# A change to a kernel

A Trainium2 kernel in Tile for eight cores. Each change is traced through the code before it is run; then its result is given, and at the end why.

## The inputs

From the reference program:

~~~python
D_MODEL = 1024
BATCH = 1
SEQ = 256
DEPTH = 1
MEM_LEN = 256
W_A = D_MODEL
A_CONV = 3
W_B = D_MODEL
B_CONV = 31
X_HEADS = 4
X_HEAD_DIM = D_MODEL // X_HEADS
W_X = X_HEADS * X_HEAD_DIM
N_BRANCH = 3
N_IN = 3 * W_A + 2 * W_B + W_X + N_BRANCH * D_MODEL
SPLITS = [W_A, 2 * W_A, 3 * W_A, 3 * W_A + 2 * W_B, 3 * W_A + 2 * W_B + W_X]
N_GROUPS = 4
EXPERTS_PER_GROUP = 8
N_EXPERTS = N_GROUPS * EXPERTS_PER_GROUP
TOP_K_IN_GROUP = 2
D_FF_EXPERT = D_MODEL // 2
EPS = 1e-6
kernel_name = "hybrid_gated_conv_xattn_hmoe"
_drawn_inputs = setup_float32
def setup_float32(seed: int = 0) -> dict:
    key = jax.random.key(0)
    ks = jax.random.split(key, 26)
    f32 = jnp.float32
    nrm = lambda k, shape, scale: jax.random.normal(k, shape, f32) * scale
    L, D = DEPTH, D_MODEL
    return {
        "x": nrm(ks[0], (BATCH, SEQ, D), 1.0),
        "mem": nrm(ks[1], (BATCH, MEM_LEN, D), 1.0),
        "mix_norm_g": 1.0 + nrm(ks[2], (L, D), 0.02),
        "mem_norm_g": 1.0 + nrm(ks[3], (L, D), 0.02),
        "w_in": nrm(ks[4], (L, D, N_IN), D ** -0.5),
        "b_gate": nrm(ks[5], (L, N_BRANCH * D), 0.02),
        "conv_a_w": nrm(ks[6], (L, A_CONV, W_A), A_CONV ** -0.5),
        "w_out_a": nrm(ks[7], (L, W_A, D), W_A ** -0.5),
        "b_glu": nrm(ks[8], (L, 2 * W_B), 0.02),
        "conv_b_w": nrm(ks[9], (L, B_CONV, W_B), B_CONV ** -0.5),
        "conv_b_b": nrm(ks[10], (L, W_B), 0.02),
        "ln_b_g": 1.0 + nrm(ks[11], (L, W_B), 0.02),
        "ln_b_b": nrm(ks[12], (L, W_B), 0.02),
        "w_out_b": nrm(ks[13], (L, W_B, D), W_B ** -0.5),
        "b_out_b": nrm(ks[14], (L, D), 0.02),
        "w_kv": nrm(ks[15], (L, D, 2 * W_X), D ** -0.5),
        "w_out_x": nrm(ks[16], (L, W_X, D), W_X ** -0.5),
        "w_o": nrm(ks[17], (L, D, D), D ** -0.5),
        "ffn_norm_g": 1.0 + nrm(ks[18], (L, D), 0.02),
        "w_group": nrm(ks[19], (L, D, N_GROUPS), D ** -0.5),
        "b_group": nrm(ks[20], (L, N_GROUPS), 0.01),
        "w_router": nrm(ks[21], (L, D, N_EXPERTS), D ** -0.5),
        "b_router": nrm(ks[22], (L, N_EXPERTS), 0.01),
        "w_gate_up": nrm(ks[23], (L, N_EXPERTS, D, 2 * D_FF_EXPERT), D ** -0.5),
        "w_down": nrm(ks[24], (L, N_EXPERTS, D_FF_EXPERT, D), D_FF_EXPERT ** -0.5),
        "final_norm_g": 1.0 + nrm(ks[25], (D,), 0.02),
    }
def setup_float32(seed=0):
    import zlib
    import numpy as np
    out = dict(_drawn_inputs(seed))
    spreads = {}
    factors = {'mem_norm_g': 8.0,
     'b_gate': 5.542,
     'b_glu': 2.888,
     'conv_b_b': 2.955,
     'ln_b_g': 28.153,
     'ln_b_b': 24.594,
     'b_out_b': 19.254,
     'b_group': 50.04,
     'b_router': 36.1,
     'final_norm_g': 7.851,
     'ffn_norm_g': 6.869}
    for name, (base, spread) in spreads.items():
        noise = np.random.default_rng([zlib.crc32(name.encode()), seed]).standard_normal(out[name].shape)
        drawn = base * np.exp(spread * noise) if base else spread * noise
        out[name] = jnp.asarray(drawn.astype(out[name].dtype))
    for name, factor in factors.items():
        out[name] = (out[name] * factor).astype(out[name].dtype)
    return out
def setup_inputs():
    return {k: jnp.asarray(v).astype(jnp.bfloat16) for k, v in setup_float32(0).items()}
~~~

## The kernel

This version passes the check below. Lines that stand in the diff are not repeated here, as marked.

~~~python
import concourse.bass as bass
from concourse import mybir
from concourse.masks import make_identity, make_upper_triangular
BF = mybir.dt.bfloat16
F16 = mybir.dt.float16
F32 = mybir.dt.float32
ALU = mybir.AluOpType
ACTF = mybir.ActivationFunctionType
AX = mybir.AxisListType
EPS = 1e-6
CAP = 64
BIG = 1e30
NT = 20
def input_shard_spec():
    eight = ("core_a", "core_b", "hbm")
    return {
        "w_gate_up": (None, eight, None, None),
        "w_down": (None, eight, None, None),
        "conv_b_w": (None, None, eight),
        "conv_a_w": (None, None, eight),
        "conv_b_b": (None, eight),
        "ln_b_g": (None, eight),
        "ln_b_b": (None, eight),
        "b_out_b": (None, eight),
        "w_out_a": (None, None, eight),
        "w_out_b": (None, None, eight),
        "w_out_x": (None, None, eight),
        "w_o": (None, None, eight),
        "w_group": (None, eight, None),
        "w_router": (None, eight, None),
    }
def kernel(tc, ins, outs):
    nc = tc.nc
    with (
        tc.sbuf_pool(name="moe", bufs=1) as mp,
        tc.sbuf_pool(name="keep", bufs=1) as kp,
# ... lines 37 to 43 stand in the diff
    out = outs[0]
    G = [list(range(8))]
    V, S, P, T, D = nc.vector, nc.scalar, nc.gpsimd, nc.tensor, nc.sync
    cur = []
    nbank = [0]
    def sb(shape, dt, name, tag=None, bufs=None):
        kw = {"bufs": bufs} if bufs else {}
# ... lines 51 to 57 stand in the diff
    cur.append(first.__enter__())
    raw = sb([128, 4, 1024], BF, "raw")
# ... lines 60 to 75 stand in the diff
    make_identity(nc, idb[:])
    P.dma_start(out=vsB[16:24], in_=rows128("mem_norm_g"))
# ... lines 78 to 84 stand in the diff
    warm = keep([128, 1], F32, "warm")
    S.activation(warm[:], zw[:, 0:1], ACTF.Tanh)
    pid = D.partition_id()
    pidt = T.partition_id()
# ... lines 89 to 109 stand in the diff
    w_av = wload("w_av", wi, c128, 128)
# ... lines 111 to 254 stand in the diff
    S.activation(thg[:], thg[:], ACTF.Tanh, bias=hb[:, 0:1], scale=0.5)
    V.tensor_tensor(vb[:], ps_v[:, 0:256], rB[:], ALU.mult)
    V.tensor_scalar(vb[:], vb[:], col(8), None, ALU.add)
    V.scalar_tensor_tensor(up[:, 30:286], thg[:], 1.0, vb[:], ALU.add, ALU.mult)
    u2 = sb([128, 2, 286], F16, "u2")
    S.copy(u2[:, 0], up[:])
# ... lines 261 to 294 stand in the diff
    st = sb([128, 4], F32, "st")
# ... lines 296 to 323 stand in the diff
    kk = sb([128, 2, 2, 256], F16, "kk")
# ... lines 325 to 336 stand in the diff
    lv = sb([128, 2], F32, "lv")
    V.tensor_tensor(lv[:], sr[:, 0:2], sr[:, 0:2], ALU.mult)
    V.tensor_tensor(lv[:], sr[:, 2:4], lv[:], ALU.subtract)
    V.tensor_scalar(lv[:], lv[:], 0.0, EPS, ALU.max, ALU.add)
    rsq(lv[:])
# ... lines 342 to 375 stand in the diff
    pr = sb([128, 2, 256], F16, "pr")
# ... lines 377 to 406 stand in the diff
        for m in range(2):
# ... lines 408 to 437 stand in the diff
    ps_yx = bank()
    XAv = XA[:].rearrange("p (d th) h (b t) -> p d b h th t", th=2, b=2)
    for h in range(2):
        for d in range(4):
            for b in range(2):
                T.matmul(ps_yx[:, 0:256], w_ox[:, 2 * d + b], XAv[:, d, b, h], start=(h == 0 and d == 0 and b == 0), stop=(h == 1 and d == 3 and b == 1))
    ps_ya = proj(w_oa, [A])
    mx_ = sb([128, 256], F32, "mx_", "k32")
    V.tensor_tensor(mx_[:], ps_yx[:, 0:256], sg[2][:], ALU.mult)
    V.tensor_tensor(mb[:], mb[:], mx_[:], ALU.add)
    ma = sb([128, 256], F32, "ma", "q32")
    V.tensor_tensor(ma[:], ps_ya[:, 0:256], sg[0][:], ALU.mult)
    V.tensor_tensor(ma[:], ma[:], mb[:], ALU.add)
# ... lines 451 to 478 stand in the diff
    ps_l = bank()
# ... lines 480 to 513 stand in the diff
    V.tensor_tensor(
        em[:].rearrange("p a (g e) -> p a g e", g=4),
        lg[:, :, 4:36].rearrange("p a (g e) -> p a g e", g=4),
        pen[:].unsqueeze(3).to_broadcast([128, 2, 4, 8]), ALU.add)
    top = sb([128, 2, 8], F32, "top")
    for a in range(2):
        V.max(top[:, a], em[:, a])
    mask = sb([128, 2, 32], F16, "mask")
    V.tensor_tensor(mask[:], em[:], top[:, :, 1:2].to_broadcast([128, 2, 32]), ALU.is_ge)
    ps_p = bank()
    T.matmul(ps_p[:, 0:32], ut[:], mask[:, 0], start=True, stop=True)
    T.matmul(ps_p[:, 32:64], ut[:], mask[:, 1], start=True, stop=False)
# ... lines 526 to 549 stand in the diff
    wsum = sb([128, 2], F32, "wsum")
    V.tensor_reduce(wsum[:], we[:], AX.X, ALU.add)
    V.tensor_tensor(wsum[:], wsum[:], gs[:], ALU.mult)
    V.reciprocal(wsum[:], wsum[:])
# ... lines 554 to 637 stand in the diff
~~~

## The check

Each version is built for the chip and then run in the instruction-level simulator with its race detector on. The run must end, and the outputs must be finite and agree with the reference within bounds. A version can fail by a data race, a semaphore race, a deadlock, NaN or inf, wrong values, a read of memory that it has not written, or a refusal by the build. The simulator fills memory that was never written with NaN and refuses most reads of bytes that still belong to an earlier tile. Tile gives a tile its slot at its first write; tiles of one tag take their slots in the order in which the code first writes them, while other ready work may be reordered; a deadlock over slots is found when the kernel is built.

## Change 1, to the kernel above

~~~diff
--- before.py
+++ after.py
@@ -37,7 +37,7 @@
         tc.psum_pool(name="ps", bufs=1) as pp,
     ):
         E = mybir.EngineType
-        with tc.manual_schedule(engines={E.PE, E.Activation, E.DVE}):
+        with tc.manual_schedule(engines={E.PE, E.Activation, E.DVE, E.Pool, E.SP}):
             body(tc, ins, outs, mp, kp, pp)
 def body(tc, ins, outs, mp, kp, pp):
     nc = tc.nc
@@ -51,7 +51,7 @@
         return cur[-1].tile(shape, dt, name=name, tag=tag or name, **kw)
     def keep(shape, dt, name):
         return kp.tile(shape, dt, name=name)
-    def bank(tag="mm", bufs=5, dt=F32):
+    def bank(tag="mm", bufs=6, dt=F32):
         nbank[0] += 1
         return pp.tile([128, 512 if dt == F32 else 1024], dt, name=f"b{nbank[0]}", tag=tag, bufs=bufs)
     first = tc.sbuf_pool(name="first", bufs=1)
@@ -60,16 +60,17 @@
     xt, mt = raw[:, 0:2], raw[:, 2:4]
     xs = ins["x"][0].rearrange("(a p) d -> p a d", p=128)
     ms = ins["mem"][0].rearrange("(a p) d -> p a d", p=128)
+    def rows128(nm):
+        return ins[nm][0].rearrange("(j p) -> j p", p=128)
     vsA = sb([8, 128], BF, "vsA")
     vsB = sb([55, 128], BF, "vsB")
     vsC = sb([39, 128], BF, "vsC")
     S.dma_start(out=xt[:, 0], in_=xs[:, 0])
-    S.dma_start(out=xt[:, 1], in_=xs[:, 1])
-    def rows128(nm):
-        return ins[nm][0].rearrange("(j p) -> j p", p=128)
-    D.dma_start(out=vsA[:], in_=rows128("mix_norm_g"))
+    D.dma_start(out=xt[:, 1], in_=xs[:, 1])
+    S.dma_start(out=vsA[:], in_=rows128("mix_norm_g"))
     D.dma_start(out=vsB[24:55], in_=ins["conv_b_w"][0])
-    D.dma_start(out=vsB[0:16], in_=rows128("b_glu"))
+    S.dma_start(out=vsB[0:16], in_=rows128("b_glu"))
+    D.dma_start(out=vsC[12:36], in_=rows128("b_gate"))
     neg = keep([128, 2], F32, "neg")
     P.memset(neg[:], -0.5)
     idb = keep([128, 128], BF, "idb")
@@ -78,7 +79,6 @@
     P.dma_start(out=vsC[0:8], in_=rows128("ffn_norm_g"))
     for i, nm in enumerate(("conv_b_b", "ln_b_g", "ln_b_b", "b_out_b")):
         P.dma_start(out=vsC[8 + i:9 + i], in_=ins[nm][:, :])
-    P.dma_start(out=vsC[12:36], in_=rows128("b_gate"))
     P.dma_start(out=vsC[36:39], in_=ins["conv_a_w"][0])
     zw = keep([128, 512], BF, "zw")
     V.memset(zw[:], 0.0)
@@ -89,21 +89,24 @@
     pidv = V.partition_id()
     wi = ins["w_in"][0].rearrange("(k p) n -> p k n", p=128)
     wkv = ins["w_kv"][0].rearrange("(k p) n -> p k n", p=128)
+    paced = []
+    def ld(o, i):
+        paced.append(D.dma_start(out=o, in_=i))
     def wload(name, src, off, n):
         t = sb([128, 8, n], BF, name)
-        D.dma_start(out=t[:], in_=src[:, :, bass.ds(off, n)])
+        ld(t[:], src[:, :, bass.ds(off, n)])
         return t
     def wload0(name):
         t = sb([128, 8, 128], BF, name)
-        D.dma_start(out=t[:], in_=ins[name][0].rearrange("(k p) n -> p k n", p=128))
+        ld(t[:], ins[name][0].rearrange("(k p) n -> p k n", p=128))
         return t
     c128 = pid * 128
     head = pid // 2
     w_gl = sb([128, 2, 8, 128], BF, "w_gl")
-    D.dma_start(out=w_gl[:, 0], in_=wi[:, :, bass.ds(c128 + 4096, 128)])
-    D.dma_start(out=w_gl[:, 1], in_=wi[:, :, bass.ds(c128 + 3072, 128)])
+    ld(w_gl[:, 0], wi[:, :, bass.ds(c128 + 4096, 128)])
+    ld(w_gl[:, 1], wi[:, :, bass.ds(c128 + 3072, 128)])
     w_gg, w_gv = w_gl[:, 0], w_gl[:, 1]
-    D.dma_start(out=mt, in_=ms)
+    ld(mt, ms)
     w_q = wload("w_q", wi, head * 256 + 5120, 256)
     w_k = wload("w_k", wkv, head * 256, 256)
     w_v = wload("w_v", wkv, head * 256 + 1024, 256)
@@ -111,144 +114,123 @@
     w_gc = wload("w_gc", wi, c128 + 2048, 128)
     w_gb = wload("w_gb", wi, c128 + 1024, 128)
     w_g = [wload(f"w_g{b}", wi, c128 + 6144 + 1024 * b, 128) for b in range(3)]
-    w_oa = wload0("w_out_a")
     w_ob = wload0("w_out_b")
     w_ox = wload0("w_out_x")
+    w_oa = wload0("w_out_a")
     w_o = wload0("w_o")
     xo = sb([128, 2, 128], BF, "xo")
     D.dma_start(out=xo[:], in_=xs[:, :, bass.ds(c128, 128)])
     wr = sb([128, 36], BF, "wr")
     D.dma_start(out=wr[:, 0:4], in_=ins["w_group"][0])
     D.dma_start(out=wr[:, 4:36], in_=ins["w_router"][0])
-    rows = keep([1, 1064], BF, "rows")
+    rows = keep([1, 296], BF, "rows")
+    P.memset(rows[:, 32:40], 0.0)
     D.dma_start(out=rows[:, 0:4], in_=ins["b_group"][:, :])
     D.dma_start(out=rows[:, 4:36], in_=ins["b_router"][:, :])
-    D.dma_start(out=rows[:, 40:1064], in_=ins["final_norm_g"][:].unsqueeze(0))
-    gu, dn, moe_dmas = [], [], []
+    D.dma_start(out=rows[:, 40:168], in_=ins["final_norm_g"][:].unsqueeze(0)[:, bass.ds(c128, 128)])
+    D.dma_start(out=rows[:, 168:296], in_=ins["ffn_norm_g"][:, bass.ds(c128, 128)])
+    gu, dn = [], []
     for e in range(4):
         gu.append(mp.tile([128, 8, 1024], BF, name=f"gu{e}"))
         dn.append(mp.tile([128, 4, 1024], BF, name=f"dn{e}"))
-    def mload(dst, src, n):
-        for q in range(n):
-            moe_dmas.append(D.dma_start(out=dst[:, 2 * q:2 * q + 2], in_=src[:, 2 * q:2 * q + 2]))
-    for pr_ in range(2):
-        for e in (2 * pr_, 2 * pr_ + 1):
-            mload(gu[e], ins["w_gate_up"][0, e].rearrange("(k p) n -> p k n", p=128), 4)
-        for e in (2 * pr_, 2 * pr_ + 1):
-            mload(dn[e], ins["w_down"][0, e].rearrange("(k p) n -> p k n", p=128), 2)
+    for q in range(2):
+        for e in (2 * q, 2 * q + 1):
+            src = ins["w_gate_up"][0, e].rearrange("(k p) n -> p k n", p=128)
+            for i in range(4):
+                ld(gu[e][:, 2 * i:2 * i + 2], src[:, 2 * i:2 * i + 2])
+        for e in (2 * q, 2 * q + 1):
+            src = ins["w_down"][0, e].rearrange("(k p) n -> p k n", p=128)
+            for i in range(2):
+                ld(dn[e][:, 2 * i:2 * i + 2], src[:, 2 * i:2 * i + 2])
     dep = mybir.DependencyInfo(mybir.DependencyClass.Sync, mybir.DependencyReason.DATA)
-    for i in range(3, len(moe_dmas)):
-        tc.add_manual_dep(moe_dmas[i].ins, moe_dmas[i - 3].ins.name, dep, reason="pace")
+    for i in range(3, len(paced)):
+        tc.add_manual_dep(paced[i].ins, paced[i - 3].ins.name, dep, reason="pace")
     id32 = keep([128, 128], F32, "id32")
     make_identity(nc, id32[:])
     idf = keep([128, 128], F16, "idf")
     make_identity(nc, idf[:])
-    ones = keep([128, 128], F16, "ones")
-    P.memset(ones[:], 1.0)
-    onesb = keep([1, 128], BF, "onesb")
-    P.memset(onesb[:], 1.0)
-    up = sb([128, 286], F32, "up")
-    P.memset(up[:, 0:30], 0.0)
-    ga = sb([128, 258], F32, "ga")
-    P.memset(ga[:, 0:2], 0.0)
-    pay32 = keep([128, 2, 64], F32, "pay")
-    P.memset(pay32[:], 0.0)
-    fin32 = keep([128, 2, 68], F32, "fin")
-    P.memset(fin32[:], 0.0)
-    ut = keep([128, 128], F16, "ut")
-    make_upper_triangular(nc, ut[:], val=1.0, diag=False)
-    iot = keep([128, CAP], F32, "iot")
-    P.iota(iot[:], pattern=[[1, CAP]], base=1, channel_multiplier=0, allow_small_or_imprecise_dtypes=True)
     def rsq(t):
         P.tensor_tensor(t, t, neg[:], ALU.pow)
-    def gather(src, dst, pat="R p f -> S p R f"):
-        with tc.collective(replica_groups=G, shared_outs=[dst], sems=1) as cc:
-            (r,) = cc.sems
-            inc = cc.remote_dma_broadcast_einops(dst, src, remote_sem=r, repeat=pat)
-            cc.wait_inc(r, inc, acquire=[dst])
-    def gather2(srcs, dsts):
-        with tc.collective(replica_groups=G, shared_outs=[d[:] for d in dsts], sems=2) as cc:
-            rs_ = cc.sems
-            incs = [cc.remote_dma_broadcast_einops(d[:], s_, remote_sem=r, repeat="R p f -> S p R f") for s_, d, r in zip(srcs, dsts, rs_)]
-            for d, r, inc in zip(dsts, rs_, incs):
-                cc.wait_inc(r, inc, acquire=[d[:]])
-    wps = bank()
-    for i in range(5):
-        T.matmul(wps[:], zw[:, 0:128], zw[:], start=True, stop=True)
+    def collective(dsts):
+        cm = tc.collective(replica_groups=G, shared_outs=[d[:] for d in dsts], sems=len(dsts))
+        return cm, cm.__enter__()
+    def bcast(cc, i, src, dst, pat="R p f -> S p R f", **kw):
+        cc.wait_later = getattr(cc, "wait_later", [])
+        kw = kw or {"repeat": pat}
+        inc = cc.remote_dma_broadcast_einops(dst[:], src, remote_sem=cc.sems[i], **kw)
+        cc.wait_inc(cc.sems[i], inc, acquire=[dst[:]])
+    sta = sb([128, 8, 4], F32, "sta")
+    cm1, cc1 = collective([sta])
+    def burn(n, src=None):
+        ps = bank("tp", 2, BF)[:].bitcast(F32)
+        for i in range(n):
+            T.matmul(ps[:], zw[:, 0:128], zw[:], start=True, stop=True)
+    burn(5)
     ss = sb([128, 2], F32, "ss")
     junk = sb([128, 1024], BF, "junk")
     junk2 = sb([128, 1024], BF, "junk2", "mT")
     vt = keep([128, 68], F32, "vt")
+    vtr = keep([128, 40], F32, "vtr")
     vpa = bank()
     vpab = vpa[:].bitcast(BF)
     hb = keep([128, 32], F32, "hb")
+    dgs = sb([128, NT, 128], BF, "dgs")
     def col(i):
         return vt[:, i:i + 1]
+    def tr(ps, src, a):
+        for j in range(8):
+            T.transpose(ps[j % 2][:, (j // 2) * 256 + a * 128:(j // 2) * 256 + a * 128 + 128], src[:, a, j * 128:(j + 1) * 128], idb[:])
+    def split(ps, both, j, gc):
+        sl = ps[j % 2][:, (j // 2) * 256:(j // 2) * 256 + 256]
+        S.activation(both[:, 0, j], sl, ACTF.Copy, scale=col(gc + j))
+        V.scalar_tensor_tensor(both[:, 1, j], sl, col(gc + j), both[:, 0, j], ALU.mult, ALU.subtract)
+    def dg(eng, k):
+        if eng is S:
+            S.activation(dgs[:, k], idb[:], ACTF.Copy, scale=hb[:, 1 + k:2 + k])
+        else:
+            eng.tensor_scalar(dgs[:, k], idb[:], hb[:, 1 + k:2 + k], None, ALU.mult)
+    V.scalar_tensor_tensor(junk2[:], xt[:, 0], 1.0, xt[:, 0], ALU.mult, ALU.mult, accum_out=ss[:, 0:1])
+    S.activation(junk[:], xt[:, 1], ACTF.Square, accum_out=ss[:, 1:2])
+    xps = [bank("tp", 2, BF) for _ in range(2)]
     T.transpose(vpab[:, 0:8], vsA[:], idb[0:8, 0:8])
+    tr(xps, xt, 0)
+    tr(xps, xt, 1)
     T.transpose(vpab[:, 64:119], vsB[:], idb[0:55, 0:55])
     V.tensor_copy(vt[:, 0:8], vpab[:, 0:8])
-    V.scalar_tensor_tensor(junk2[:], xt[:, 0], 1.0, xt[:, 0], ALU.mult, ALU.mult, accum_out=ss[:, 0:1])
-    vtr = keep([128, 40], F32, "vtr")
+    rs = sb([128, 2], F32, "rs")
+    V.tensor_scalar(rs[:], ss[:], 1.0 / 1024, EPS, ALU.mult, ALU.add)
+    rsq(rs[:])
+    V.tensor_copy(vt[:, 10:41], vpab[:, 88:119])
     V.tensor_copy(vtr[:, 0:16], vpab[:, 64:80])
-    V.tensor_copy(vt[:, 41:49], vpab[:, 80:88])
-    V.tensor_copy(vt[:, 10:41], vpab[:, 88:119])
     V.tensor_copy(vt[:, 8:10], vtr[:, 0:16].rearrange("p (s c) -> p s c", c=8)[:, :, bass.ds(pidv, 1)].rearrange("p s c -> p (s c)"))
     V.tensor_scalar(hb[:], vt[:, 9:41], 0.5, None, ALU.mult)
-    dgs = sb([128, NT, 128], BF, "dgs")
-    for k in range(8):
-        V.tensor_scalar(dgs[:, k], idb[:], hb[:, 1 + k:2 + k], None, ALU.mult)
-    for k in range(NT - 4, NT):
-        P.tensor_scalar(dgs[:, k], idb[:], hb[:, 1 + k:2 + k], None, ALU.mult)
-    xps = [bank("tp", 2, BF) for _ in range(2)]
-    for a in range(2):
-        for j in range(8):
-            T.transpose(xps[j % 2][:, (j // 2) * 256 + a * 128:(j // 2) * 256 + a * 128 + 128], xt[:, a, j * 128:(j + 1) * 128], idb[:])
-    S.activation(junk[:], xt[:, 1], ACTF.Square, accum_out=ss[:, 1:2])
-    def split(ps, both, j, gc, eng):
-        sl = ps[j % 2][:, (j // 2) * 256:(j // 2) * 256 + 256]
-        S.activation(both[:, 0, j], sl, ACTF.Copy, scale=col(gc + j))
-        if eng is P:
-            t = cur[-1].tile([128, 256], F32, name="s32", tag="s32", bufs=2)
-            S.activation(t[:], sl, ACTF.Copy, scale=col(gc + j))
-            P.tensor_tensor(both[:, 1, j], t[:], both[:, 0, j], ALU.subtract)
-        else:
-            V.scalar_tensor_tensor(both[:, 1, j], sl, col(gc + j), both[:, 0, j], ALU.mult, ALU.subtract)
-    rs = sb([128, 2], F32, "rs")
+    V.tensor_copy(vt[:, 41:49], vpab[:, 80:88])
+    NP = NT // 2
+    for k in range(NT - NP, NT):
+        dg(P, k)
     xT = sb([128, 2, 8, 256], BF, "xT")
     ps_g, ps_v = bank(), bank()
-    def acc(ps, w, rhs, i, j, c0=0):
-        T.matmul(ps, w[:, j, c0:c0 + 128], rhs, start=(i == 0 and j == 0), stop=(i == 1 and j == 7))
     rB = sb([128, 256], F32, "rB")
     rp = bank()
     def spread(src, dst):
         for a in range(2):
             T.matmul(dst[:, a * 128:(a + 1) * 128], src[:, a:a + 1].to_broadcast([128, 128]), id32[:], start=True, stop=True)
     for j in range(8):
-        split(xps, xT, j, 0, V)
-        if j == 1:
-            V.tensor_scalar(rs[:], ss[:], 1.0 / 1024, EPS, ALU.mult, ALU.add)
-            rsq(rs[:])
+        split(xps, xT, j, 0)
         for i in range(2):
             for ps, w in ((ps_g, w_gg), (ps_v, w_gv)):
                 T.matmul(ps[:, 0:256], w[:, j, :], xT[:, i, j], start=(i == 0 and j == 0), stop=(i == 1 and j == 7))
         if j == 5:
             spread(rs, rp)
     S.copy(rB[:], rp[:, 0:256])
-    vpb = bank()
-    vpbb = vpb[:].bitcast(BF)
-    T.transpose(vpbb[:, 0:39], vsC[:], idb[0:39, 0:39])
-    V.tensor_copy(vt[:, 49:61], vpbb[:, 0:12])
-    V.tensor_copy(vt[:, 64:67], vpbb[:, 36:39])
-    V.tensor_copy(vtr[:, 0:24], vpbb[:, 12:36])
-    V.tensor_copy(vt[:, 61:64], vtr[:, 0:24].rearrange("p (s c) -> p s c", c=8)[:, :, bass.ds(pidv, 1)].rearrange("p s c -> p (s c)"))
-    V.tensor_copy(vt[:, 67:68], vt[:, 49:57][:, bass.ds(pidv, 1)])
-    for k in range(8, NT - 4):
-        V.tensor_scalar(dgs[:, k], idb[:], hb[:, 1 + k:2 + k], None, ALU.mult)
+    for k in range(NT - NP):
+        dg(S if k % 2 else V, k)
     mps = [bank("tp", 2, BF) for _ in range(2)]
-    for j in range(8):
-        for a in range(2):
-            T.transpose(mps[j % 2][:, (j // 2) * 256 + a * 128:(j // 2) * 256 + a * 128 + 128], mt[:, a, j * 128:(j + 1) * 128], idb[:])
+    tr(mps, mt, 0)
+    tr(mps, mt, 1)
     mT = sb([128, 2, 8, 256], BF, "mT")
+    up = sb([128, 286], F32, "up")
+    P.memset(up[:, 0:30], 0.0)
     thg = sb([128, 256], F32, "thg")
     vb = sb([128, 256], F32, "vb")
     V.tensor_tensor(thg[:], ps_g[:, 0:256], rB[:], ALU.mult)
@@ -261,34 +243,48 @@
     V.tensor_tensor(u2[:, 1], up[:], u2[:, 0], ALU.subtract)
     th = (pidt % 2) * 128
     thv = (pidv % 2) * 128
-    qps = [bank(), bank()]
-    def qproj(b, js):
-        for j in js:
+    ps_q = bank()
+    def qproj(b):
+        for j in range(8):
             for i in range(2):
-                T.matmul(qps[b][:, 0:128], w_q[:, j, b * 128:b * 128 + 128], xT[:, i, j, bass.ds(th, 128)], start=(i == 0 and j == 0), stop=(i == 1 and j == 7))
-    qproj(0, range(8))
-    qproj(1, range(4))
+                T.matmul(ps_q[:, b * 128:b * 128 + 128], w_q[:, j, b * 128:b * 128 + 128], xT[:, i, j, bass.ds(th, 128)], start=(i == 0 and j == 0), stop=(i == 1 and j == 7))
+    qproj(0)
+    qproj(1)
+    for j in range(8):
+        split(mps, mT, j, 41)
     ps_c = bank()
     for i in range(2):
         for k in range(NT):
             T.matmul(ps_c[:, 0:256], dgs[:, k], u2[:, i, k:k + 256], start=(i == 0 and k == 0), stop=(i == 1 and k == NT - 1))
+    vpb = bank()
+    vpbb = vpb[:].bitcast(BF)
+    T.transpose(vpbb[:, 0:39], vsC[:], idb[0:39, 0:39])
     cv = [sb([128, 256], F32, f"cv{i}") for i in range(2)]
-    V.tensor_scalar(cv[0][:], up[:, NT:NT + 256], hb[:, 1 + NT:2 + NT], col(57), ALU.mult, ALU.add)
-    V.tensor_scalar(cv[1][:], up[:, NT + 1:NT + 257], hb[:, 2 + NT:3 + NT], None, ALU.mult)
+    for i in range(2):
+        V.tensor_scalar(cv[i][:], up[:, NT + i:NT + i + 256], hb[:, 1 + NT + i:2 + NT + i], None, ALU.mult)
     for k in range(NT + 2, 31):
         c_ = cv[(k - NT) % 2]
         V.scalar_tensor_tensor(c_[:], up[:, k:k + 256], hb[:, 1 + k:2 + k], c_[:], ALU.mult, ALU.add)
-    V.tensor_tensor(cv[0][:], cv[0][:], cv[1][:], ALU.add)
-    V.tensor_tensor(cv[0][:], cv[0][:], ps_c[:, 0:256], ALU.add)
-    for j in range(8):
-        split(mps, mT, j, 41, V if j % 2 else P)
+    V.tensor_copy(vt[:, 49:61], vpbb[:, 0:12])
+    V.tensor_tensor(cv[1][:], cv[0][:], cv[1][:], ALU.add)
+    V.scalar_tensor_tensor(cv[0][:], ps_c[:, 0:256], col(57), cv[1][:], ALU.add, ALU.add)
     ssm = sb([128, 2], F32, "ssm")
     for a in range(2):
         S.activation(junk[:], mt[:, a], ACTF.Square, accum_out=ssm[:, a:a + 1])
     P.tensor_scalar(ssm[:], ssm[:], 1.0 / 1024, EPS, ALU.mult, ALU.add)
     rsq(ssm[:])
-    qproj(1, range(4, 8))
-    ps_ct = bank("ct", 1)
+    def proj(w, rhs, c0=0, ps=None, js=range(8)):
+        ps = ps or bank()
+        n = 8 * len(rhs)
+        for j in js:
+            for i, r in enumerate(rhs):
+                k = j * len(rhs) + i
+                T.matmul(ps[:, 0:256], w[:, j, c0:c0 + 128], r[:, j], start=(k == 0), stop=(k == n - 1))
+        return ps
+    mTs = [mT[:, 0], mT[:, 1]]
+    xTs = [xT[:, 0], xT[:, 1]]
+    k0 = proj(w_k, mTs, 0, js=range(4))
+    ps_ct = bank()
     for a in range(2):
         T.matmul(ps_ct[:, a * 128:(a + 1) * 128], cv[0][:, a * 128:(a + 1) * 128], id32[:], start=True, stop=True)
     ct = ps_ct[:, 0:256].rearrange("p (a c) -> p a c", a=2)
@@ -296,28 +292,18 @@
     V.tensor_reduce(st[:, 0:2], ct, AX.X, ALU.add)
     for a in range(2):
         S.activation(junk[:, 0:128], ct[:, a], ACTF.Square, accum_out=st[:, 2 + a:3 + a])
-    sta = sb([128, 8, 4], F32, "sta")
-    gather(st[:], sta[:])
-    def proj(w, rhs, c0=0):
-        ps = bank()
-        n = 8 * len(rhs)
-        for i, r in enumerate(rhs):
-            for j in range(8):
-                k = i * 8 + j
-                T.matmul(ps[:, 0:256], w[:, j, c0:c0 + 128], r[:, j], start=(k == 0), stop=(k == n - 1))
-        return ps
-    mTs = [mT[:, 0], mT[:, 1]]
-    xTs = [xT[:, 0], xT[:, 1]]
-    kps = [proj(w_k, mTs, 0)]
+    bcast(cc1, 0, st[:], sta)
+    cm1.__exit__(None, None, None)
+    proj(w_k, mTs, 0, k0, range(4, 8))
     rpm = bank()
     spread(ssm, rpm)
-    kps.append(proj(w_k, mTs, 128))
+    kps = [k0, proj(w_k, mTs, 128)]
     rBm = sb([128, 256], F32, "rBm")
     S.copy(rBm[:], rpm[:, 0:256])
     q32 = sb([128, 2, 128], F32, "q32")
     qq = sb([128, 2, 2, 128], F16, "qq")
     for b in range(2):
-        V.tensor_tensor(q32[:, b], qps[b][:, 0:128], rB[:, bass.ds(thv, 128)], ALU.mult)
+        V.tensor_tensor(q32[:, b], ps_q[:, b * 128:b * 128 + 128], rB[:, bass.ds(thv, 128)], ALU.mult)
     S.copy(qq[:, 0], q32[:])
     V.tensor_tensor(qq[:, 1], q32[:], qq[:, 0], ALU.subtract)
     k32 = sb([128, 2, 256], F32, "k32")
@@ -325,12 +311,20 @@
     for b in range(2):
         V.tensor_tensor(k32[:, b], kps[b][:, 0:256], rBm[:], ALU.mult)
         S.copy(kk[:, 0, b], k32[:, b])
+    for b in range(2):
         V.tensor_tensor(kk[:, 1, b], k32[:, b], kk[:, 0, b], ALU.subtract)
+    SG = [sb([128, 8, 256], F16, "SGh", "w_gl"), sb([128, 8, 256], F16, "SGl", "w_q")]
+    XA = sb([128, 8, 2, 256], F16, "XA", "raw")
+    XAf = XA[:].rearrange("p r h f -> p r (h f)")
+    A = sb([128, 8, 256], F16, "A", "w_k")
+    cm2, cc2 = collective([SG[0], SG[1], XAf, A])
+    V.tensor_copy(vt[:, 64:67], vpbb[:, 36:39])
+    V.tensor_copy(vtr[:, 0:24], vpbb[:, 12:36])
+    V.tensor_copy(vt[:, 61:64], vtr[:, 0:24].rearrange("p (s c) -> p s c", c=8)[:, :, bass.ds(pidv, 1)].rearrange("p s c -> p (s c)"))
+    V.tensor_copy(vt[:, 67:68], vt[:, 49:57][:, bass.ds(pidv, 1)])
     half = keep([128, 5], F32, "half")
-    P.tensor_scalar(half[:, 0:2], vt[:, 58:60], 0.5, None, ALU.mult)
-    P.tensor_scalar(half[:, 2:5], vt[:, 61:64], 0.5, None, ALU.mult)
-    gw = keep([128, 36], F32, "gw")
-    P.tensor_scalar(gw[:], wr[:], col(67), None, ALU.mult)
+    V.tensor_scalar(half[:, 0:2], vt[:, 58:60], 0.5, None, ALU.mult)
+    V.tensor_scalar(half[:, 2:5], vt[:, 61:64], 0.5, None, ALU.mult)
     sr = sb([128, 4], F32, "sr")
     V.tensor_reduce(sr[:], sta[:].rearrange("p r f -> p f r"), AX.X, ALU.add)
     V.tensor_scalar(sr[:], sr[:], 1.0 / 1024, None, ALU.mult)
@@ -342,34 +336,24 @@
     nu = sb([128, 2, 128], F32, "nu")
     for a in range(2):
         V.tensor_scalar(nu[:, a], ct[:, a], sr[:, a:a + 1], lv[:, a:a + 1], ALU.subtract, ALU.mult)
-    vps = []
-    for a in range(2):
+    ps_s = bank()
+    HL = ((0, 0), (0, 1), (1, 0))
+    n = 0
+    for h1, h2 in HL:
+        for b in range(2):
+            T.matmul(ps_s[:, 0:256], qq[:, h1, b], kk[:, h2, b], start=(n == 0), stop=(n == 5))
+            n += 1
+    def vproj(a):
         ps = bank()
         for i in range(2):
             for j in range(8):
                 T.matmul(ps[:, 0:256], mT[:, i, j, a * 128:(a + 1) * 128], w_v[:, j, :], start=(i == 0 and j == 0), stop=(i == 1 and j == 7))
-        vps.append(ps)
-        if a == 0:
-            ps_s = bank()
-            HL = ((0, 0), (0, 1), (1, 0))
-            n = 0
-            for b in range(2):
-                for h1, h2 in HL:
-                    T.matmul(ps_s[:, 0:256], qq[:, h1, b], kk[:, h2, b], start=(n == 0), stop=(n == 5))
-                    n += 1
+        return ps
+    vps = [vproj(0)]
     ps_n = bank()
     for a in range(2):
         T.matmul(ps_n[:, a * 128:(a + 1) * 128], nu[:, a], id32[:], start=True, stop=True)
-    lth = sb([128, 256], F32, "lth", "thg")
-    S.activation(lth[:], ps_n[:, 0:256], ACTF.Tanh, bias=half[:, 1:2], scale=half[:, 0:1])
-    ls = sb([128, 256], F32, "ls", "vb")
-    V.tensor_scalar(ls[:], ps_n[:, 0:256], half[:, 0:1], half[:, 1:2], ALU.mult, ALU.add)
-    V.scalar_tensor_tensor(ls[:], lth[:], 1.0, ls[:], ALU.add, ALU.mult)
-    sp = sb([128, 2, 256], F16, "sp")
-    S.copy(sp[:, 0], ls[:])
-    V.tensor_tensor(sp[:, 1], ls[:], sp[:, 0], ALU.subtract)
-    SG = [sb([128, 8, 256], F16, "SGh", "w_gl"), sb([128, 8, 256], F16, "SGl", "w_q")]
-    gather2([sp[:, 0], sp[:, 1]], SG)
+    vps.append(vproj(1))
     mx = sb([128, 1], F32, "mx")
     sm = sb([128, 1], F32, "sm")
     pe = sb([128, 256], F32, "pe")
@@ -377,30 +361,35 @@
     V.tensor_reduce(mx[:], ps_s[:, 0:256], AX.X, ALU.max)
     V.tensor_scalar(mx[:], mx[:], -0.0625, None, ALU.mult)
     S.activation(pe[:], ps_s[:, 0:256], ACTF.Exp, bias=mx[:], scale=0.0625, accum_out=sm[:])
+    lth = sb([128, 256], F32, "lth", "thg")
+    S.activation(lth[:], ps_n[:, 0:256], ACTF.Tanh, bias=half[:, 1:2], scale=half[:, 0:1])
+    ls = sb([128, 256], F32, "ls", "vb")
     V.reciprocal(sm[:], sm[:])
     V.tensor_scalar(pe[:], pe[:], sm[:], None, ALU.mult)
     S.copy(pr[:, 0], pe[:])
     V.tensor_tensor(pr[:, 1], pe[:], pr[:, 0], ALU.subtract)
+    V.tensor_scalar(ls[:], ps_n[:, 0:256], half[:, 0:1], half[:, 1:2], ALU.mult, ALU.add)
+    V.scalar_tensor_tensor(ls[:], lth[:], 1.0, ls[:], ALU.add, ALU.mult)
+    sp = sb([128, 2, 256], F16, "sp")
+    S.copy(sp[:, 0], ls[:])
+    V.tensor_tensor(sp[:, 1], ls[:], sp[:, 0], ALU.subtract)
+    bcast(cc2, 0, sp[:, 0], SG[0])
+    bcast(cc2, 1, sp[:, 1], SG[1])
     vv = sb([128, 2, 2, 256], F16, "vv")
     for a in range(2):
         S.activation(vv[:, a, 0], vps[a][:, 0:256], ACTF.Copy, scale=ssm[:, a:a + 1])
         V.scalar_tensor_tensor(vv[:, a, 1], vps[a][:, 0:256], ssm[:, a:a + 1], vv[:, a, 0], ALU.mult, ALU.subtract)
     ps_av = proj(w_av, xTs)
-    ps_gc = proj(w_gc, xTs)
     pst = bank("tp", 2, F16)
     for h in range(2):
         for m in range(2):
             c = (2 * h + m) * 128
             T.transpose(pst[:, c:c + 128], pr[:, h, m * 128:(m + 1) * 128], idf[:])
     pT = sb([128, 2, 2, 128], F16, "pT")
-    pTf = pT[:].rearrange("p h m t -> p (h m t)")
-    S.copy(pTf[:], pst[:, 0:512])
-    rB2 = sb([128, 256], F32, "rB2", "s32", 2)
-    P.tensor_tensor(rB2[:], rB[:], rB[:], ALU.mult)
-    av = sb([128, 256], F32, "av", "k32")
-    V.tensor_tensor(av[:], ps_av[:, 0:256], rB2[:], ALU.mult)
-    V.tensor_tensor(ga[:, 2:258], ps_gc[:, 0:256], av[:], ALU.mult)
-    ps_gb = proj(w_gb, xTs)
+    S.copy(pT[:].rearrange("p h m t -> p (h m t)"), pst[:, 0:512])
+    rB2 = sb([128, 256], F32, "rB2")
+    V.tensor_tensor(rB2[:], rB[:], rB[:], ALU.mult)
+    ps_gc = proj(w_gc, xTs)
     ps_x = bank()
     for b in range(2):
         n = 0
@@ -408,30 +397,39 @@
             for h1, h2 in HL:
                 T.matmul(ps_x[:, b * 128:(b + 1) * 128], vv[:, m, h1, b * 128:(b + 1) * 128], pT[:, h2, m], start=(n == 0), stop=(n == 5))
                 n += 1
+    av = sb([128, 256], F32, "av", "k32")
+    V.tensor_tensor(av[:], ps_av[:, 0:256], rB2[:], ALU.mult)
     xb = sb([128, 2, 256], F16, "xb")
     S.copy(xb[:, 0], ps_x[:, 0:256])
     V.tensor_tensor(xb[:, 1], ps_x[:, 0:256], xb[:, 0], ALU.subtract)
-    XA = sb([128, 8, 2, 256], F16, "XA", "raw")
-    gather(xb[:].rearrange("p h f -> p (h f)"), XA[:].rearrange("p r h f -> p r (h f)"))
+    bcast(cc2, 2, xb[:].rearrange("p h f -> p (h f)"), XAf)
+    ga = sb([128, 258], F32, "ga")
+    P.memset(ga[:, 0:2], 0.0)
+    V.tensor_tensor(ga[:, 2:258], ps_gc[:, 0:256], av[:], ALU.mult)
+    ps_gb = proj(w_gb, xTs)
     ca_ = sb([128, 256], F32, "ca_", "cv1")
     V.tensor_scalar(ca_[:], ga[:, 0:256], col(64), None, ALU.mult)
     for k in (1, 2):
         V.scalar_tensor_tensor(ca_[:], ga[:, k:k + 256], col(64 + k), ca_[:], ALU.mult, ALU.add)
-    gbr = sb([128, 256], F32, "gbr", "q32")
-    V.scalar_tensor_tensor(gbr[:], ps_gb[:, 0:256], 1.0 / 64, rB[:], ALU.mult, ALU.mult)
+    V.scalar_tensor_tensor(ca_[:], ca_[:], 1.0 / 64, rB[:], ALU.mult, ALU.mult)
     ab = sb([128, 256], F16, "ab")
-    V.tensor_tensor(ab[:], gbr[:], ca_[:], ALU.mult)
-    A = sb([128, 8, 256], F16, "A", "w_k")
-    gather(ab[:], A[:])
+    V.tensor_tensor(ab[:], ps_gb[:, 0:256], ca_[:], ALU.mult)
+    bcast(cc2, 3, ab[:], A)
+    cm2.__exit__(None, None, None)
     sg = []
-    for b in range(3):
+    for b in (1, 2, 0):
         ps = proj(w_g[b], xTs)
         t = sb([128, 256], F32, f"sg{b}")
         V.tensor_tensor(t[:], ps[:, 0:256], rB[:], ALU.mult)
         S.activation(t[:], t[:], ACTF.Tanh, bias=half[:, 2 + b:3 + b], scale=0.5)
         c = 32.0 if b == 0 else 0.5
-        P.tensor_scalar(t[:], t[:], c, c, ALU.mult, ALU.add)
+        S.activation(t[:], t[:], ACTF.Copy, scale=c, bias=c)
         sg.append(t)
+    sg = [sg[2], sg[0], sg[1]]
+    M = [sb([128, 8, 256], F16, "Mh", "mT"), sb([128, 8, 256], F16, "Ml", "w_v")]
+    Z1 = keep([128, 8, 74], F32, "Z1")
+    Z = keep([128, 8, 256], BF, "Z")
+    cm3, cc3 = collective([M[0], M[1], Z1, Z])
     ps_yb = proj(w_ob, SG)
     mb = sb([128, 256], F32, "mb", "cv1")
     V.scalar_tensor_tensor(mb[:], ps_yb[:, 0:256], col(60), sg[1][:], ALU.add, ALU.mult)
@@ -451,28 +449,35 @@
     mg = sb([128, 2, 256], F16, "mg", "rBm")
     S.copy(mg[:, 0], ma[:])
     V.tensor_tensor(mg[:, 1], ma[:], mg[:, 0], ALU.subtract)
-    M = [sb([128, 8, 256], F16, "Mh", "mT"), sb([128, 8, 256], F16, "Ml", "w_v")]
-    gather2([mg[:, 0], mg[:, 1]], M)
-    bias_ps = bank()
-    T.matmul(bias_ps[:, 0:36], onesb[:], rows[:, 0:36], start=True, stop=True)
-    rbias = keep([128, 36], F32, "rbias")
-    S.copy(rbias[:], bias_ps[:, 0:36])
-    fg = keep([128, 1024], F32, "fg")
-    for h in range(2):
-        fp = bank()
-        T.matmul(fp[:], onesb[:], rows[:, 40 + 512 * h:552 + 512 * h], start=True, stop=True)
-        S.copy(fg[:, 512 * h:512 * h + 512], fp[:])
+    bcast(cc3, 0, mg[:, 0], M[0])
+    bcast(cc3, 1, mg[:, 1], M[1])
+    onesb = keep([1, 128], BF, "onesb")
+    P.memset(onesb[:], 1.0)
+    ones = keep([128, 128], F16, "ones")
+    P.memset(ones[:], 1.0)
+    ut = keep([128, 128], F16, "ut")
+    make_upper_triangular(nc, ut[:], val=1.0, diag=False)
+    iot = keep([128, CAP], F32, "iot")
+    P.iota(iot[:], pattern=[[1, CAP]], base=1, channel_multiplier=0, allow_small_or_imprecise_dtypes=True)
+    rw_ps = bank()
+    T.matmul(rw_ps[:, 0:296], onesb[:], rows[:], start=True, stop=True)
+    rw = keep([128, 296], F32, "rw")
+    S.copy(rw[:], rw_ps[:, 0:296])
+    rbias, fg, ng = rw[:, 0:36], rw[:, 40:168], rw[:, 168:296]
+    gw = keep([128, 36], F32, "gw")
+    V.tensor_scalar(gw[:], wr[:], col(67), None, ALU.mult)
     ps_w = bank()
     for a in range(2):
         T.matmul(ps_w[:, a * 128:(a + 1) * 128], xo[:, a], idb[:], start=(a == 0), stop=False, skip_group_check=True)
+    ps_t = bank()
+    for a in range(2):
+        T.matmul(ps_t[:, a * 128:(a + 1) * 128], idb[:], xo[:, a], start=(a == 0), stop=False, skip_group_check=True)
+    burn(5)
     for h in range(2):
         for r in range(8):
             T.matmul(ps_w[:, 0:256], w_o[:, r], M[h][:, r], start=False, stop=(h == 1 and r == 7), skip_group_check=True)
     nT = sb([128, 256], F32, "nT", "nu")
     S.copy(nT[:], ps_w[:, 0:256])
-    ps_t = bank()
-    for a in range(2):
-        T.matmul(ps_t[:, a * 128:(a + 1) * 128], idb[:], xo[:, a], start=(a == 0), stop=False, skip_group_check=True)
     for a in range(2):
         for r in range(8):
             T.matmul(ps_t[:, a * 128:(a + 1) * 128], M[0][:, r, a * 128:(a + 1) * 128], w_o[:, r], start=False, stop=(a == 1 and r == 7), skip_group_check=True)
@@ -480,34 +485,35 @@
     for a in range(2):
         T.matmul(ps_l[:, a * 64:a * 64 + 36], nT[:, a * 128:(a + 1) * 128], gw[:], start=True, stop=True)
     jk = sb([128, 128], F32, "jk", "vb")
-    for a in range(2):
-        S.activation(jk[:], ps_t[:, a * 128:(a + 1) * 128], ACTF.Square, accum_out=pay32[:, a, 36:37])
-    V.tensor_copy(pay32[:, :, 0:36], ps_l[:, 0:128].rearrange("p (a f) -> p a f", a=2)[:, :, 0:36])
+    pay = keep([128, 2, 37], F32, "pay")
+    for a in range(2):
+        S.activation(jk[:], ps_t[:, a * 128:(a + 1) * 128], ACTF.Square, accum_out=pay[:, a, 36:37])
+    V.tensor_copy(pay[:, :, 0:36], ps_l[:, 0:128].rearrange("p (a f) -> p a f", a=2)[:, :, 0:36])
+    bcast(cc3, 2, pay[:].rearrange("p a f -> p (a f)"), Z1)
     xnew = keep([128, 2, 128], F32, "xnew")
     V.tensor_copy(xnew[:].rearrange("p a f -> p (a f)"), ps_t[:, 0:256])
-    zx = keep([128, 2, 128], F16, "zx")
-    V.tensor_copy(zx[:], xnew[:])
+    zx = keep([128, 2, 128], BF, "zx")
+    V.tensor_tensor(zx[:], xnew[:], ng.unsqueeze(1).to_broadcast([128, 2, 128]), ALU.mult)
+    bcast(cc3, 3, zx[:].rearrange("p a f -> p (a f)"), Z)
+    cm3.__exit__(None, None, None)
     first.__exit__(None, None, None)
     second = tc.sbuf_pool(name="second", bufs=1, reuse_waits="tile")
     cur.append(second.__enter__())
-    Z1 = sb([128, 8, 128], F32, "Z1")
-    gather(pay32[:].rearrange("p a f -> p (a f)"), Z1[:])
-    Z = sb([128, 8, 256], F16, "Z")
-    gather(zx[:].rearrange("p a f -> p (a f)"), Z[:])
     L = sb([128, 2, 37], F32, "L")
-    V.tensor_reduce(L[:], Z1[:].rearrange("p r (a f) -> p a f r", a=2)[:, :, 0:37, :], AX.X, ALU.add)
+    V.tensor_reduce(L[:], Z1[:].rearrange("p r (a f) -> p a f r", a=2), AX.X, ALU.add)
     rz = sb([128, 2], F32, "rz")
     V.tensor_scalar(rz[:], L[:, :, 36], 1.0 / 1024, EPS, ALU.mult, ALU.add)
     rsq(rz[:])
     lg = sb([128, 2, 36], F32, "lg")
     for a in range(2):
-        V.scalar_tensor_tensor(lg[:, a], L[:, a, 0:36], rz[:, a:a + 1], rbias[:], ALU.mult, ALU.add)
+        V.scalar_tensor_tensor(lg[:, a], L[:, a, 0:36], rz[:, a:a + 1], rbias, ALU.mult, ALU.add)
+    Zs = sb([128, 2, 8, 128], BF, "Zs")
+    for a in range(2):
+        S.activation(Zs[:, a], Z[:, :, a * 128:(a + 1) * 128], ACTF.Copy, scale=rz[:, a:a + 1])
     gm = sb([128, 2], F32, "gm")
     V.tensor_reduce(gm[:], lg[:, :, 0:4], AX.X, ALU.max)
     gd = sb([128, 2, 4], F32, "gd")
     V.tensor_tensor(gd[:], lg[:, :, 0:4], gm[:].unsqueeze(2).to_broadcast([128, 2, 4]), ALU.subtract)
-    ge = sb([128, 2, 4], F32, "ge")
-    S.activation(ge[:], gd[:], ACTF.Exp)
     pen = sb([128, 2, 4], F32, "pen")
     V.tensor_scalar(pen[:], gd[:], 0.0, -BIG, ALU.is_lt, ALU.mult)
     em = sb([128, 2, 32], F32, "em")
@@ -526,24 +532,24 @@
     T.matmul(ps_p[:, 32:64], ones[:], mask[:, 0], start=False, stop=True)
     wd = sb([128, 2, 32], F32, "wd")
     V.tensor_tensor(wd[:], em[:], top[:, :, 0:1].to_broadcast([128, 2, 32]), ALU.subtract)
-    we = sb([128, 2, 32], F32, "we")
-    S.activation(we[:], wd[:], ACTF.Exp)
     pown = sb([128, 2, 4], F32, "pown")
     po = pidv * 4
     V.scalar_tensor_tensor(pown[:], ps_p[:, 0:64].rearrange("p (a e) -> p a e", a=2)[:, :, bass.ds(po, 4)], 1.0, mask[:, :, bass.ds(po, 4)], ALU.add, ALU.mult)
-    sel = sb([128, 2, 4 * CAP], F16, "sel")
-    for e in range(4):
-        for a in range(2):
-            V.tensor_scalar(sel[:, a, e * CAP:(e + 1) * CAP], iot[:], pown[:, a, e:e + 1], rz[:, a:a + 1], ALU.is_equal, ALU.mult)
+    sel = sb([128, 2, 4, CAP], BF, "sel")
+    iotb = iot[:].unsqueeze(1).to_broadcast([128, 4, CAP])
+    for a in range(2):
+        V.tensor_tensor(sel[:, a], iotb, pown[:, a].unsqueeze(2).to_broadcast([128, 4, CAP]), ALU.is_equal)
+    ge = sb([128, 2, 4], F32, "ge")
+    S.activation(ge[:], gd[:], ACTF.Exp)
+    we = sb([128, 2, 32], F32, "we")
+    S.activation(we[:], wd[:], ACTF.Exp)
     zg = sb([128, 8, 4 * CAP], BF, "zg")
-    for r in range(8):
+    for r2 in range(4):
         ps = bank()
-        for a in range(2):
-            T.matmul(ps[:, 0:256], Z[:, r, a * 128:a * 128 + 128], sel[:, a], start=(a == 0), stop=(a == 1))
-        if r % 2:
-            V.tensor_scalar(zg[:, r], ps[:, 0:256], col(49 + r), None, ALU.mult)
-        else:
-            S.activation(zg[:, r], ps[:, 0:256], ACTF.Copy, scale=col(49 + r))
+        for r in range(2):
+            for a in range(2):
+                T.matmul(ps[:, r * 256:(r + 1) * 256], Zs[:, a, 2 * r2 + r], sel[:, a].rearrange("p e c -> p (e c)"), start=(a == 0), stop=(a == 1))
+        (V.tensor_copy if r2 % 2 else S.copy)(zg[:, 2 * r2:2 * r2 + 2].rearrange("p r c -> p (r c)"), ps[:])
     gs = sb([128, 2], F32, "gs")
     V.tensor_reduce(gs[:], ge[:], AX.X, ALU.add)
     V.tensor_tensor(we[:], we[:], mask[:], ALU.mult)
@@ -554,84 +560,94 @@
     V.tensor_scalar(wsum[:], wsum[:], 0.5, None, ALU.mult)
     comb = sb([128, 2, 4], F32, "comb")
     V.tensor_tensor(comb[:], we[:, :, bass.ds(po, 4)], wsum[:].unsqueeze(2).to_broadcast([128, 2, 4]), ALU.mult)
-    selw = sb([128, 2, 4 * CAP], F16, "selw")
-    for e in range(4):
-        for a in range(2):
-            V.tensor_scalar(selw[:, a, e * CAP:(e + 1) * CAP], iot[:], pown[:, a, e:e + 1], comb[:, a, e:e + 1], ALU.is_equal, ALU.mult)
-    swT = sb([128, 2, 256], F16, "swT")
-    gps = []
-    for q in range(2):
-        pg, pu = bank(), bank()
-        gps.append((pg, pu))
-        for n, ps in enumerate((pg, pu)):
-            for k in range(8):
-                for i in range(2):
-                    e = 2 * q + i
-                    T.matmul(ps[i * 64:(i + 1) * 64, :], zg[:, k, e * CAP:(e + 1) * CAP], gu[e][:, k, n * 512:(n + 1) * 512], start=(k == 0), stop=(k == 7))
-        if q == 0:
-            pw = bank("tp", 2, F16)
-            for a in range(2):
-                for s in range(2):
-                    T.transpose(pw[:, s * 256 + a * 128:s * 256 + a * 128 + 128], selw[:, a, s * 128:(s + 1) * 128], idf[:])
-            S.copy(swT[:].rearrange("p s t -> p (s t)"), pw[:, 0:512])
-    hTs = []
-    for q in range(2):
-        pg, pu = gps[q]
+    selw = sb([128, 2, 4, CAP], BF, "selw")
+    for a in range(2):
+        V.tensor_tensor(selw[:, a], sel[:, a], comb[:, a].unsqueeze(2).to_broadcast([128, 4, CAP]), ALU.mult)
+    Y = sb([128, 8, 256], BF, "Y")
+    F = sb([128, 8, 130 * 2], BF, "F")
+    F32v = F[:].bitcast(F32)
+    cm4, cc4 = collective([Y, F32v])
+    swT = sb([128, 2, 256], BF, "swT")
+    def gate_up(q, n):
+        ps = bank()
+        for k in range(8):
+            for i in range(2):
+                e = 2 * q + i
+                T.matmul(ps[i * 64:(i + 1) * 64, :], zg[:, k, e * CAP:(e + 1) * CAP], gu[e][:, k, n * 512:(n + 1) * 512], start=(k == 0), stop=(k == 7))
+        return ps
+    def act1(q, pg):
         tg = sb([128, 512], F32, f"tg{q}")
         S.activation(tg[:], pg[:], ACTF.Tanh, scale=0.5)
         V.scalar_tensor_tensor(tg[:], tg[:], 1.0, pg[:], ALU.add, ALU.mult)
+        return tg
+    def act2(q, tg, pu):
         h_ = sb([128, 512], BF, f"h{q}")
         V.tensor_tensor(h_[:], tg[:], pu[:], ALU.mult)
+        return h_
+    def hT_(q, h_):
         ph = bank("tp", 2, BF)
         for k in range(4):
             T.transpose(ph[:, k * 128:(k + 1) * 128], h_[:, k * 128:(k + 1) * 128], idb[:])
         hT = sb([128, 4, 128], BF, f"hT{q}")
         S.copy(hT[:].rearrange("p k s -> p (k s)"), ph[:, 0:512])
-        hTs.append(hT)
-    ysb = []
-    for q in range(2):
-        yb = sb([128, 1024], F16, f"yb{q}")
+        return hT
+    def down(q, hT):
+        yb = sb([128, 1024], BF, f"yb{q}")
         for n in range(2):
             ps = bank()
             for k in range(4):
                 for i in range(2):
-                    T.matmul(ps[i * 64:(i + 1) * 64, :], hTs[q][:, k, i * 64:(i + 1) * 64], dn[2 * q + i][:, k, n * 512:(n + 1) * 512], start=(k == 0), stop=(k == 3))
+                    T.matmul(ps[i * 64:(i + 1) * 64, :], hT[:, k, i * 64:(i + 1) * 64], dn[2 * q + i][:, k, n * 512:(n + 1) * 512], start=(k == 0), stop=(k == 3))
             (S.copy if n else V.tensor_copy)(yb[:, n * 512:(n + 1) * 512], ps[:])
-        ysb.append(yb)
+        return yb
+    pg0 = gate_up(0, 0)
+    tg0 = act1(0, pg0)
+    pu0 = gate_up(0, 1)
+    pw = bank("tp", 2, BF)
+    for a in range(2):
+        for s in range(2):
+            T.transpose(pw[:, s * 256 + a * 128:s * 256 + a * 128 + 128], selw[:, a].rearrange("p e c -> p (e c)")[:, s * 128:(s + 1) * 128], idb[:])
+    S.copy(swT[:].rearrange("p s t -> p (s t)"), pw[:, 0:512])
+    h0 = act2(0, tg0, pu0)
+    pg1 = gate_up(1, 0)
+    tg1 = act1(1, pg1)
+    pu1 = gate_up(1, 1)
+    hT0 = hT_(0, h0)
+    h1 = act2(1, tg1, pu1)
+    y0 = down(0, hT0)
+    hT1 = hT_(1, h1)
+    y1 = down(1, hT1)
+    ysb = [y0, y1]
     Pt = sb([128, 8, 2, 128], BF, "Pt")
+    pcs = {}
     for a in range(2):
         for n in range(2):
-            ps = bank()
+            pcs[a, n] = bank()
             for q in range(2):
-                T.matmul(ps[:], swT[:, q, a * 128:(a + 1) * 128], ysb[q][:, n * 512:(n + 1) * 512], start=(q == 0), stop=(q == 1))
-            (S.copy if n else V.tensor_copy)(Pt[:, 4 * n:4 * n + 4, a], ps[:].rearrange("p (r f) -> p r f", r=4))
-    Y = sb([128, 8, 256], BF, "Y")
-    with tc.collective(replica_groups=G, shared_outs=[Y[:]], sems=1) as cc:
-        (r_,) = cc.sems
-        inc = cc.remote_dma_broadcast_einops(Y[:], Pt[:].rearrange("p s a f -> p s (a f)"), remote_sem=r_, rearrange="R p S f -> S p R f")
-        cc.wait_inc(r_, inc, acquire=[Y[:]])
-    fin = fin32[:].bitcast(BF)
+                T.matmul(pcs[a, n][:], swT[:, q, a * 128:(a + 1) * 128], ysb[q][:, n * 512:(n + 1) * 512], start=(q == 0), stop=(q == 1))
+            (S.copy if n else V.tensor_copy)(Pt[:, 4 * n:4 * n + 4, a], pcs[a, n][:].rearrange("p (r f) -> p r f", r=4))
+    bcast(cc4, 0, Pt[:].rearrange("p s a f -> p s (a f)"), Y, rearrange="R p S f -> S p R f")
+    fin = keep([128, 130 * 2], BF, "fin")
+    fin32 = fin[:].bitcast(F32)
     xf = sb([128, 2, 128], F32, "xf")
     fj = sb([128, 128], F32, "fj")
     psf = bank()
     for r in range(8):
         T.matmul(psf[:, 0:256], idb[:], Y[:, r], start=(r == 0), stop=(r == 7))
     V.tensor_tensor(xf[:].rearrange("p a f -> p (a f)"), psf[:, 0:256], xnew[:].rearrange("p a f -> p (a f)"), ALU.add)
-    V.tensor_copy(fin[:, :, 0:128], xf[:])
-    for a in range(2):
-        S.activation(fj[:], xf[:, a], ACTF.Square, accum_out=fin32[:, a, 64:65])
-    F32t = sb([128, 8, 136], F32, "F")
-    F = F32t[:].bitcast(BF)
-    gather(fin32[:].rearrange("p a f -> p (a f)"), F32t[:])
+    V.tensor_tensor(fin[:, 0:256].rearrange("p (a f) -> p a f", a=2), xf[:], fg.unsqueeze(1).to_broadcast([128, 2, 128]), ALU.mult)
+    for a in range(2):
+        S.activation(fj[:], xf[:, a], ACTF.Square, accum_out=fin32[:, 128 + a:129 + a])
+    bcast(cc4, 1, fin32, F32v)
+    cm4.__exit__(None, None, None)
     fs = sb([128, 2], F32, "fs")
-    V.tensor_reduce(fs[:], F32t[:].rearrange("p r (a f) -> p a f r", a=2)[:, :, 64, :], AX.X, ALU.add)
+    V.tensor_reduce(fs[:], F32v[:, :, 128:130].rearrange("p r a -> p a r"), AX.X, ALU.add)
     V.tensor_scalar(fs[:], fs[:], 1.0 / 1024, EPS, ALU.mult, ALU.add)
     rsq(fs[:])
     ov = out[0].rearrange("(a p) d -> p a d", p=128)
-    ob = sb([128, 2, 1024], BF, "ob")
-    for a in range(2):
-        V.scalar_tensor_tensor(
-            ob[:, a].rearrange("p (r f) -> p r f", r=8), F[:, :, a * 136:a * 136 + 128], fs[:, a:a + 1],
-            fg[:].rearrange("p (r f) -> p r f", r=8), ALU.mult, ALU.mult)
-        D.dma_start(out=ov[:, a], in_=ob[:, a])
+    ob = [sb([128, 8, 128], BF, f"ob{a}") for a in range(2)]
+    S.activation(ob[0][:], F[:, :, 0:128], ACTF.Copy, scale=fs[:, 0:1])
+    V.tensor_scalar(ob[1][:], F[:, :, 128:256], fs[:, 1:2], None, ALU.mult)
+    D.dma_start(out=ov[:, 1], in_=ob[1][:].rearrange("p r f -> p (r f)"))
+    S.dma_start(out=ov[:, 0], in_=ob[0][:].rearrange("p r f -> p (r f)"))
     second.__exit__(None, None, None)
~~~

### Trace

1. Hunks in order.
 - Manual schedule gains Pool and SP.
 - PSUM tag "mm" goes from 5 to 6 slots; tag "ct" disappears later.
 - The opening loads move between the SP and ACT queues; `vsC[12:36]` moves to SP.
 - Weight loads go through `ld`, except the router's into `wr`, and the pace edges cover all that do.
 - `rows` shrinks to 296 columns, with a memset of 32:40.
 - `collective`/`bcast` split each exchange into an early entry and later sends (cm1 to cm4).
 - `burn` uses "tp". The prologue, `split`, `dg`, Q projection, convolution, K, scores, V and A-branch are reordered.
 - `Z1`, `Z`, `fin`, `pay` are in `keep`, unpadded; `zx`, `sel`, `selw`, `yb` are bf16; `ng` and `fg` are applied before sending.
 - The MoE is split into functions; the output goes out on two queues.

2. PSUM space. `bufs=6` for "mm" plus `bank("tp", 2, ...)` gives 8 banks of 2 KiB. The only "ct" request became `ps_ct = bank()`, so the total is exactly 8.

3. Can the six "mm" slots jam with engines in program order? First writes on PE run vpa, ps_g, ps_v, rp, ps_q, ps_c.
 - vpb is the seventh; vpa is free after `V.tensor_copy(vt[:, 41:49], vpab[:, 80:88])`, long before on V.
 - k0 and ps_ct take banks freed by `thg`, `vb` or `S.copy(rB...)`. ps_c is read before `ps_ct` can start, because `cv[0]` depends on it.
 - At kps[1] the live set is ps_q, vpb, k0, ps_ct, rpm, kps1: six. ps_s needs a release, but its operands `qq` and `kk` already require ps_q, k0 and kps1 to be read.
 - At vps[1] the live set is at most ps_s, vps0, ps_n, vps1 and ps_ct, since vpb's V reads precede `nu`, which ps_n needs.
 - ps_av, ps_gc and ps_x wait for ps_ct, ps_s, ps_n and vps; their readers stand earlier on V and S and need no later PE result.
 - In the MoE, pg0, pu0, pg1, pu1 and two down banks make six; pg0 is read by `act1(0, pg0)`. No cycle appears.

4. "tp" order: burn, xps0, xps1, mps0, mps1, pst, burn, pw, ph, ph. xps1 takes burn's slot, which has no reader to wait for. mps waits for the last x `split`, whose S and V instructions stand before any mps reader. That is orderly.

5. Accumulation flags.
 - `ps_q` now holds both halves: b=0 closes before b=1's start clears the bank's bits, and closed data stays.
 - `k0` is split over `range(4)` and `range(4, 8)`: k=0 starts, k=7 pauses, k=8 resumes, k=15 stops. The matmuls between go to ps_ct, another bank.
 - `ps_w` and `ps_t` are open together in two banks, and `burn(5)` writes a third.
 - In `zg`, r=0 closes before r=1 starts.

6. Vector columns. `hb` reads vt 9:41: 10:41 comes from vpab 88:119, and 9 from the `vt[:, 8:10]` copy, both earlier. `split(mps, mT, j, 41)` reads 41 to 48, already copied. `col(57)` is read after `V.tensor_copy(vt[:, 49:61], vpbb[:, 0:12])`. 61:64, 64:67 and 67 precede `half`, `ca_` and `gw`. Convolution taps 0 to 19 use dgs: 10 to 19 by Pool, 0 to 9 alternating V and S. Taps 20 to 30 use hb columns 21 to 31, inside 32.

7. Is any part of `rows` unwritten when `rows[:]` is read whole? 0:4 and 4:36 are loaded, 32:40 is memset first, then 40:168 and 168:296 are loaded. All 296 are covered. The 32:36 overlap is a tracked write-after-write.

8. Pool in program order. Could an entry or wait block something that a peer needs?
 - cm1 stands before `rsq(rs[:])`, and `sta` has its own tag.
 - cm2's destinations reuse w_gl, w_q, raw and w_k. Their last readers (GLU matmuls, `qproj`, the `ssm` squares, `kps`) all stand before the entry, and the Pool work they need, `rsq(ssm[:])`, does too.
 - cm3 reuses mT and w_v, last read by `vproj(1)`, also earlier.
 - cm4's Y and F lie in `second`, after `first.__exit__`. Every first-pool reader is earlier in the code, and `reuse_waits="tile"` covers the bytes.
 - In `bcast` each core sends index i before `wait_inc` on index i, with its own semaphore, in the same order on all cores. So in the code send i stands ahead of wait i on every core, and no ring of waits forms.
 - The memsets of `onesb` and `ones`, and `ut` and `iot`, follow cm3's waits on Pool. PE needs `onesb` only after `mg`'s producers, so nothing those waits require hangs on it.

9. SP: every `paced[i]` waits for `paced[i - 3]`, an earlier transfer into an unshared first tile or a MoE tile. The `rows` load waits for one early Pool memset. The edges point backwards only.

10. Other shared tags, beside "thg" (thg, lth). "cv1": cv[1], ca_, mb. "k32": k32, av, mx_. "q32": q32, ma. "vb": vb, ls, jk. "nu": nu, nT. "rBm": rBm, mg. Each is first written in code order and its predecessor is read earlier on the same chain. `rB2` left "s32", which no longer exists.

11. Arithmetic.
 - `pay` 2x37 makes 74, matching Z1; 0:36 and 36 are all written.
 - `zx` carries ffn gain, `Zs` carries rz, `sel` is 0/1, so zg equals the old product with slightly different rounding.
 - `fin`: 256 bf16 plus fp32 words 128 and 129 fill 260 bf16; `F32v[:, :, 128:130]` reads those sums.
 - `fg` is the core's own 128 columns, and ob orders r then f as the output does.
 - `sg` built as (1, 2, 0) is restored by `[sg[2], sg[0], sg[1]]`.
 - bf16 for `zx`, `swT` and `yb` affects expert outputs, not routing: `nT`, `gw` and `ps_l` stay fp32.

12. Legality. Pool touches only SBUF in the new lines; the PSUM readers are V and S, with at most one PSUM tensor input on V. `S.activation(t[:], t[:], ACTF.Copy, scale=c, bias=c)` uses immediates; the Trainium skill gives ACTIVATE as func(scale*in + bias).

13. SBUF: moe is 98304 bytes; the first pool loses the two `s32` tiles and gains `rB2`; keep gains `Z1`, `Z` and `rw` while losing `fg` and most of `rows`. Growth is a few KiB. The total, roughly 184 KiB, is well under 208.

14. No fault was followed to an end. The riskiest new access is the early opening of cm2 over w_k and raw; `kps = [k0, proj(w_k, mTs, 128)]` and the `ssm` squares standing before the entry close it. Residual doubt: behaviour of an open collective around other instructions, and bf16 rounding. The forecast is a pass.

Verdict before the run: it passes the check (chance of passing: 77 in 100).

### Result

The version passed the check.

## Why change 1 passed

A near version read memory that it had not written, or went out of bounds:

~~~text
concourse.bass_interp.WorkerFailure: Worker process crashed during simulation: 1 (exit code 1), 2 (exit code 1), 3 (exit code 1), 4 (exit code 1), 8 (exit code 1)
Worker 1 raised RuntimeError: Attempt to read data for sbuf tensor rows_177 (id: 30) accessed memory that's partially uninitialized
(The other workers' errors are in this exception's `raised`, and on stderr.)
~~~

From that version to this one:

~~~diff
--- before.py
+++ after.py
@@ -125,4 +125,5 @@
     D.dma_start(out=wr[:, 4:36], in_=ins["w_router"][0])
     rows = keep([1, 296], BF, "rows")
+    P.memset(rows[:, 32:40], 0.0)
     D.dma_start(out=rows[:, 0:4], in_=ins["b_group"][:, :])
     D.dma_start(out=rows[:, 4:36], in_=ins["b_router"][:, :])
~~~

The rule, from the message and the stated check: a matmul's read of never-written SBUF bytes fails. The place is `T.matmul(rw_ps[:, 0:296], onesb[:], rows[:], start=True, stop=True)`, which reads all 296 columns of `rows`.

The loads write 0:4, 4:36, 40:168 and 168:296. Columns 36:40, 4 bf16 values or 8 bytes, have no load. Only `P.memset(rows[:, 32:40], 0.0)` writes them. Its overlap at 32:36 is harmless because the `b_router` load into 4:36 follows in code, and Tile orders the two writes.

The near version differs by that one line and stops with "sbuf tensor rows_177 (id: 30) accessed memory that's partially uninitialized". The message names the tensor but not the reader; that matmul is the only printed read of `rows`.

The kernel before the change left the same gap but never read it: it used `rows[:, 0:36]` and slices from column 40 on. Joining the two broadcasts into one matmul made the gap readable. Output columns 36:40 of `rw` are not used: `rbias`, `fg` and `ng` take 0:36, 40:168 and 168:296. On a chip, stale values there would likely stay in the unused columns (not run).

The trace in hindsight. Step 7 decided it: it listed the writers of `rows` and found the memset filling the gap.

Step 8 is false in "follow cm3's waits on Pool": `wait_inc` by default executes nothing and holds no engine; later accesses of the acquired buffers wait.

Step 9 is false in "unshared first tile": `w_gl`, `w_q`, `w_k`, `w_v` and `raw` lend their tags to later tiles, as step 8 itself lists.

Step 13 is false in "roughly 184 KiB, is well under 208": the named tiles sum to about 206 KiB before padding (98304 moe, about 98.6 thousand bytes first, 14400 keep), under 2 KiB below 208. That step guessed. It is false too in "Growth is a few KiB": by the named tiles keep grows by 1632 bytes and the first pool shrinks by 1024, a net growth of 608 bytes.

The pass settles the doubts over open collectives and bf16 rounding for these inputs in the simulator.

To carry over. When separate reads of one tile are merged into a single whole-tile read, list the column ranges that its loads write and check that something writes every gap before the read.
